# A change to a kernel

A Trainium2 kernel in raw Bass. Each change is traced through the code before it is run; then its result is given, and at the end why.

## The inputs

From the reference program:

~~~python
D_MODEL = 2048
BATCH = 1
SEQ = 512
DEPTH = 1
CHUNK = 64
Q_BLOCK = 128
EPS = 1e-6
ATT_HEADS = 8
ATT_KV_HEADS = 2
HEAD_DIM = 128
ATT_WIDTH = ATT_HEADS * HEAD_DIM
KV_WIDTH = ATT_KV_HEADS * HEAD_DIM
IDX_HEADS = 16
IDX_DIM = 64
INDEX_TOPK = 256
ROPE_THETA = 500000.0
ROPE_FRACTION = 4
SSM_GROUP_CH = 16
SSM_GROUPS = 32
SSM_WIDTH = SSM_GROUPS * SSM_GROUP_CH
SSM_STATE = 64
DT_MIN = 0.001
DT_MAX = 0.1
N_BRANCH = 2
SPLITS = (ATT_WIDTH, KV_WIDTH, KV_WIDTH, ATT_WIDTH,
          IDX_HEADS * IDX_DIM, IDX_DIM, IDX_HEADS,
          SSM_WIDTH, SSM_WIDTH,
          N_BRANCH * D_MODEL)
IN_WIDTH = sum(SPLITS)
kernel_name = "hybrid_dsa_s5_gated_merge"
_drawn_inputs = setup_inputs
def setup_inputs(seed: int = 0) -> dict:
    key = jax.random.key(seed)
    ks = jax.random.split(key, 20)
    f32 = jnp.float32
    def nrm(k, shape, scale):
        return jax.random.normal(k, shape, f32) * scale
    x = jax.random.normal(ks[0], (BATCH, SEQ, D_MODEL), f32)
    offset = jax.random.randint(ks[1], (BATCH, 1), 0, 4096, dtype=jnp.int32)
    positions = offset + jnp.arange(SEQ, dtype=jnp.int32)[None, :]
    g_norm = 1.0 + nrm(ks[2], (DEPTH, D_MODEL), 0.01)
    w_in = nrm(ks[3], (DEPTH, D_MODEL, IN_WIDTH), D_MODEL ** -0.5)
    b_merge = nrm(ks[4], (DEPTH, N_BRANCH * D_MODEL), 0.01)
    a_re = -0.5 + nrm(ks[5], (DEPTH, SSM_GROUPS, SSM_STATE), 0.01)
    a_im = (math.pi * jnp.arange(SSM_STATE, dtype=f32))[None, None, :] + nrm(ks[6], (DEPTH, SSM_GROUPS, SSM_STATE), 0.01)
    log_dt = jax.random.uniform(ks[7], (DEPTH, SSM_GROUPS), f32, math.log(DT_MIN), math.log(DT_MAX))
    ssm_b_re = nrm(ks[8], (DEPTH, SSM_GROUPS, SSM_STATE, SSM_GROUP_CH), (2 * SSM_GROUP_CH) ** -0.5)
    ssm_b_im = nrm(ks[9], (DEPTH, SSM_GROUPS, SSM_STATE, SSM_GROUP_CH), (2 * SSM_GROUP_CH) ** -0.5)
    ssm_c_re = nrm(ks[10], (DEPTH, SSM_GROUPS, SSM_GROUP_CH, SSM_STATE), SSM_STATE ** -0.5)
    ssm_c_im = nrm(ks[11], (DEPTH, SSM_GROUPS, SSM_GROUP_CH, SSM_STATE), SSM_STATE ** -0.5)
    ssm_d = nrm(ks[12], (DEPTH, SSM_GROUPS, SSM_GROUP_CH), 1.0)
    w_glu = nrm(ks[13], (DEPTH, SSM_WIDTH, SSM_WIDTH), SSM_WIDTH ** -0.5)
    b_glu = nrm(ks[14], (DEPTH, SSM_WIDTH), 0.01)
    w_att_out = nrm(ks[15], (DEPTH, ATT_WIDTH, D_MODEL), ATT_WIDTH ** -0.5)
    w_ssm_out = nrm(ks[16], (DEPTH, SSM_WIDTH, D_MODEL), SSM_WIDTH ** -0.5)
    w_out = nrm(ks[17], (DEPTH, D_MODEL, D_MODEL), D_MODEL ** -0.5)
    g_final = 1.0 + nrm(ks[18], (D_MODEL,), 0.01)
    return {"x": x, "positions": positions, "g_norm": g_norm, "w_in": w_in, "b_merge": b_merge,
            "a_re": a_re, "a_im": a_im, "log_dt": log_dt, "ssm_b_re": ssm_b_re, "ssm_b_im": ssm_b_im,
            "ssm_c_re": ssm_c_re, "ssm_c_im": ssm_c_im, "ssm_d": ssm_d, "w_glu": w_glu, "b_glu": b_glu,
            "w_att_out": w_att_out, "w_ssm_out": w_ssm_out, "w_out": w_out, "g_final": g_final}
def setup_inputs(seed=0):
    import zlib
    import numpy as np
    out = dict(_drawn_inputs(seed))
    spreads = {}
    factors = {'g_norm': 8.0,
     'b_merge': 42.529,
     'a_re': 64.0,
     'a_im': 48.168,
     'log_dt': 49.48,
     'ssm_b_re': 64.0,
     'ssm_b_im': 64.0,
     'ssm_c_re': 64.0,
     'ssm_c_im': 64.0,
     'b_glu': 64.0,
     'g_final': 32.297}
    for name, (base, spread) in spreads.items():
        noise = np.random.default_rng([zlib.crc32(name.encode()), seed]).standard_normal(out[name].shape)
        drawn = base * np.exp(spread * noise) if base else spread * noise
        out[name] = __import__('jax').numpy.asarray(drawn.astype(out[name].dtype))
    for name, factor in factors.items():
        out[name] = (out[name] * factor).astype(out[name].dtype)
    return out
~~~

## The kernel

This version passes the check below. Parts that the changes do not touch are left out, as marked.

~~~python
from contextlib import ExitStack
import concourse.bass as bass
import numpy as np
from concourse import mybir
F32 = mybir.dt.float32
F32R = mybir.dt.float32r
I32 = mybir.dt.int32
ALU = mybir.AluOpType
ACT = mybir.ActivationFunctionType
AX_X = mybir.AxisListType.X
P = 128
SEQ = 512
D = 2048
TOK = SEQ // P
KD = D // P
EPS = 1e-6
HEADS, KV_HEADS, HD = 8, 2, 128
ATT_W, KV_W = HEADS * HD, KV_HEADS * HD
IDX_HEADS, IDX_DIM, TOPK, CHUNK = 16, 64, 128, 64
THETA = 500000.0
GROUPS, GCH, STATE = 32, 16, 64
SSM_W = GROUPS * GCH
PAIRS = GROUPS // 2
QUADS = PAIRS // 4
WIDTHS = (ATT_W, KV_W, KV_W, ATT_W, IDX_HEADS * IDX_DIM, IDX_DIM, IDX_HEADS, SSM_W, SSM_W, 2 * D)
COL_Q, COL_K, COL_V, COL_AG, COL_QI, COL_KI, COL_WI, COL_U, COL_SG, COL_MERGE = (
# ... lines 27 to 34 left out
PI = float(np.pi)
INV_2PI = float(1.0 / (2.0 * np.pi))
E_BASE = 32
# ... lines 38 to 42 left out
UNIT0, TILE0 = {}, {}
_u = _t = 0
for _name, _n, _k in SEGMENTS:
    UNIT0[_name], TILE0[_name] = _u, _t
    _u, _t = _u + _n, _t + _n * _k
# ... lines 48 to 53 stand in the diff
        m, e = np.frexp(x)
        part = float(np.ldexp(np.round(m * 4096.0), e - 12))
        parts.append(part)
        x = x - part
    return parts
def constants():
    row = np.arange(P)
    freq = np.zeros((P, 6), np.float32)
    half = HD // 8
# ... lines 63 to 65 left out
    half = IDX_DIM // 8
# ... lines 67 to 74 left out
def hybrid_kernel(nc, x, positions, g_norm, w_in, b_merge, a_re, a_im, log_dt, b_re, b_im, c_re, c_im, d_skip,
                  w_glu, b_glu, w_att_out, w_ssm_out, w_out, g_final, c_cols, c_ident, c_parity, out):
    w_in_v = w_in[0].rearrange("(k p) n -> p k n", p=P)
    w_att_v = w_att_out[0].rearrange("(k p) n -> p k n", p=P)
    w_ssm_v = w_ssm_out[0].rearrange("(k p) n -> p k n", p=P)
    w_glu_v = w_glu[0].rearrange("(k p) n -> p k n", p=P)
# ... lines 81 to 86 stand in the diff
        def region(size):
            at = cursor[0]
            cursor[0] += size
            return at
        def at(name, offset, shape, dt=F32):
            return nc.alloc_sbuf_tensor_at(name, [P] + shape, dt, offset=offset)
        KB = 1024
# ... lines 94 to 97 left out
        w_lo = at("w_lo", w_at, [SLOTS, UNIT], F32R)
        w_hi = at("w_hi", region(8 * KB * SLOTS), [SLOTS, UNIT], F32R)
        uT = at("uT", region(8 * KB), [QUADS, SEQ])
# ... lines 101 to 109 stand in the diff
            size = int(np.prod(shape)) * 4
# ... lines 111 to 116 stand in the diff
        kT = take("kT", [KV_HEADS, SEQ])
# ... lines 118 to 125 stand in the diff
        vT = take("vT", [KV_HEADS, SEQ])
        pos_i = at("pos_i", o[0] - 4 * KB, [SEQ], I32)
        pos_f = at("pos_f", o[0] - 2 * KB, [SEQ])
        assert o[0] <= r1 + 32 * KB
# ... lines 130 to 138 left out
        o[0] = r2 + 16 * KB
        b_raw = take("b_raw", [2, PAIRS, GCH])
        b_bar = at("b_bar", o[0], [2, PAIRS, GCH])
        b_lo = [None, at("b_lo1", o[0] - 2 * KB, [QUADS, P], F32R)]
# ... lines 143 to 149 stand in the diff
        o[0] = r2
        prod = take("prod", [2, SEQ])
        x_ri = take("x_ri", [2, 2, SEQ])
        u_hi, u_lo = take("u_hi", [SEQ], F32R), take("u_lo", [SEQ], F32R)
# ... lines 154 to 169 left out
        assert o[0] <= r3 + 16 * KB
        a_lo = at("a_lo", r3, [HEADS, SEQ], F32R)
        s_hi = at("s_hi", r3, [QUADS, SEQ], F32R)
        s_lo = at("s_lo", r3 + 8 * KB, [QUADS, SEQ], F32R)
# ... lines 174 to 182 stand in the diff
        assert cursor[0] <= nc.sbuf_usable_end, cursor[0]
        nc.alloc_sbuf_tensor("arena", [P, (cursor[0] - nc.sbuf_base) // 4], F32)
        banks = [ctx.enter_context(nc.psum_tensor(f"bank{i}", [P, 512], F32)) for i in range(8)]
        stream_bank, pair_bank, turn_bank, sum_bank = banks[0:2], banks[2:4], banks[4:6], banks[6:8]
        def sem(name):
            return ctx.enter_context(nc.semaphore(name))
        raw_loaded = [sem(f"raw_loaded{i}") for i in range(SLOTS)]
        high_done, split_done = sem("high_done"), sem("split_done")
        tile_done, tile_free = sem("tile_done"), sem("tile_free")
        x_loaded = [sem(f"x_loaded{t}") for t in range(TOK)]
        ident_loaded, consts_loaded, g_loaded, ssm_loaded = (sem(n) for n in ("ident_loaded", "consts_loaded", "g_loaded", "ssm_loaded"))
        rstd_ready = sem("rstd_ready")
        rms_done, h_turned, h_high, h_low = (sem(n) for n in ("rms_done", "h_turned", "h_high", "h_low"))
        h_ready = sem("h_ready")
        v_step, a_step = sem("v_step"), sem("a_step")
        ang_ready, table_done = sem("ang_ready"), sem("table_done")
        kidx_ready = sem("kidx_ready")
        qidx_ready, logit_done, relu_done, acc_done = (sem(n) for n in ("qidx_ready", "logit_done", "relu_done", "acc_done"))
        wv_turned, wv_ready = sem("wv_turned"), sem("wv_ready")
        qk_ready = sem("qk_ready")
        scores_done, masked, exp_done, probs_ready, p_turned, pT_ready, pv_done, att_ready = (
            sem(n) for n in ("scores_done", "masked", "exp_done", "probs_ready", "p_turned", "pT_ready", "pv_done", "att_ready"))
        a_high, a_low = sem("a_high"), sem("a_low")
        par_go, par_done = sem("par_go"), sem("par_done")
        ssm_w_ready, ssm_w_turned, c_w_done = sem("ssm_w_ready"), sem("ssm_w_turned"), sem("c_w_done")
        bu_done, bu_used, x_ready, y_done, y_ready, gelu_done = (
            sem(n) for n in ("bu_done", "bu_used", "x_ready", "y_done", "y_ready", "gelu_done"))
        gate_ready, gate_used = sem("gate_ready"), sem("gate_used")
        s_ready, g_ready, m_high, m_low = sem("s_ready"), sem("g_ready"), sem("m_high"), sem("m_low")
        bank_taken, squares_done, final_done, stored = (sem(n) for n in ("bank_taken", "squares_done", "final_done", "stored"))
        scale_ready, rest_ready, final_rest_done = sem("scale_ready"), sem("rest_ready"), sem("final_rest_done")
        xg_ready = sem("xg_ready")
# ... lines 215 to 220 stand in the diff
                if u >= UNIT0[name]:
                    return TILE0[name] + (u - UNIT0[name] + 1) * k
            return 0
# ... lines 224 to 228 left out
        def units(name):
            n = dict((s, c) for s, c, _ in SEGMENTS)[name]
            return range(UNIT0[name], UNIT0[name] + n)
        LAST_UNIT = UNIT0["out"] + 16
        @block.sync
        def _(sp):
            def raw(slot, k):
                return w_raw[:, slot, :].rearrange("p (k n) -> p k n", k=k)
            def load(u, k, source):
                if u >= SLOTS:
                    sp.wait_ge(tile_done, tiles_through(u - SLOTS))
                sp.dma_start(raw(u % SLOTS, k), source).then_inc(raw_loaded[u % SLOTS], 16)
            def w_in_cols(col):
                return w_in_v[:, :, col:col + P]
            sp.dma_start(xt[:, 0, :], x_v[0]).then_inc(x_loaded[0], 16)
            sp.dma_start(ident[:, :], c_ident).then_inc(ident_loaded, 16)
            sp.dma_start(g_row[:, :], g_norm.to_broadcast([P, D])).then_inc(g_loaded, 16)
            for t in range(1, TOK):
                sp.dma_start(xt[:, t, :], x_v[t]).then_inc(x_loaded[t], 16)
# ... lines 248 to 250 left out
            for dst, src in ((cols[:, :], c_cols), (pos_i[:, :], positions.to_broadcast([P, SEQ]))):
                sp.dma_start(dst, src).then_inc(consts_loaded, 16)
            for i, u in enumerate(units("qidx")):
                load(u, KD, w_in_cols(COL_QI + P * i))
            with nc.allow_non_contiguous_dma(reason="one column per feature tile"):
                sp.dma_start(g_cols[:, 0:32], b_merge[0].rearrange("(c p) -> p c", p=P)).then_inc(ssm_loaded, 16)
                sp.dma_start(g_cols[:, 32:36], b_glu[0].rearrange("(c p) -> p c", p=P)).then_inc(ssm_loaded, 16)
                sp.dma_start(g_cols[:, 36:40], d_skip[0].rearrange("(q g) c -> (g c) q", q=QUADS)).then_inc(ssm_loaded, 16)
            for name, col in (("k", COL_K), ("v", COL_V), ("q", COL_Q), ("attgate", COL_AG), ("u", COL_U)):
                for i, u in enumerate(units(name)):
# ... lines 261 to 269 stand in the diff
            for i, u in enumerate(units("ssmout")):
                load(u, 4, w_ssm_v[:, :, SSM_W * i:SSM_W * (i + 1)])
            for i, u in enumerate(units("merge1")):
                load(u, KD, w_in_cols(COL_MERGE + D + EARLY * P + P * i))
            for half in range(2):
                for c in range(8):
                    load(UNIT0["out"] + 8 * half + c, 2, w_out_v[:, 2 * c:2 * c + 2, half * 1024:half * 1024 + 1024])
                if half == 0:
                    sp.wait_ge(gate_used, 2 * KD)
                    for t in range(TOK):
                        sp.dma_start(res[:, t, :], x_v[t]).then_inc(res_loaded, 16)
                    sp.wait_ge(m_low, KD)
                    sp.dma_start(g_last[:, :], g_final.rearrange("(a d) -> a d", a=1).to_broadcast([P, D])
                                 ).then_inc(gf_loaded, 16)
            for t in range(TOK):
                sp.wait_ge(final_done, t + 1)
                sp.dma_start(out_v[t][:, 0:V_COLS], res[:, t, 0:V_COLS]).then_inc(stored, 16)
                sp.wait_ge(final_rest_done, t + 1)
                sp.dma_start(out_v[t][:, V_COLS:D], res[:, t, V_COLS:D]).then_inc(stored, 16)
# ... lines 289 to 302 left out
        def _(pe):
# ... lines 304 to 353 left out
            product_high_first(stream_bank[0][0:width, :],
                               [(w_hi[:, 0, k * width:(k + 1) * width], w_lo[:, 0, k * width:(k + 1) * width], k)
                                for k in range(KD)], h_hi, h_lo).then_inc(tile_done, 1)
# ... lines 357 to 365 left out
            last.then_inc(wv_turned, 1)
            for i in range(1, 8):
                qi(1 + i, i)
            idx_items = [(b, h) for b in range(1, TOK) for h in range(IDX_HEADS)]
# ... lines 370 to 384 stand in the diff
                unit = project(name, h_hi, h_lo, KD)
                for i in range(count):
                    first = ITEMS_PER_UNIT * done
# ... lines 388 to 390 left out
                    if (name, i) == ("q", 0):
                        pe.wait_ge(wv_ready, 1)
                        pe.wait_ge(tile_free, TILE0["v"] + KV_HEADS)
# ... lines 394 to 397 left out
                        last.then_inc(wv_turned, 1)
# ... lines 399 to 438 left out
            attout = project("attout", [a_hi[:, k, :] for k in range(8)], [a_lo[:, k, :] for k in range(8)], 8)
# ... lines 440 to 463 left out
            def bu_of(j):
# ... lines 465 to 472 left out
                rows = [slice(32 * ((j + p) % 4), 32 * ((j + p) % 4) + 32) for p in (0, 1)]
# ... lines 474 to 498 left out
            for half in range(2):
                for c in range(8):
# ... lines 501 to 523 left out
                    last.then_inc(tile_done, 1)
        @block.scalar
        def _(act):
            count = [0]
            def link(ins):
                count[0] += 1
                ins.then_inc(a_step, 1)
                act.wait_ge(a_step, count[0])
            highs = [0]
            def high_through(u_last):
                for u in range(highs[0], min(u_last + 1, LAST_UNIT)):
                    n_el = KD * (IDX_DIM + IDX_HEADS) if u == 0 else UNIT
                    act.wait_ge(raw_loaded[u % SLOTS], 16 * (u // SLOTS + 1))
                    nc.scalar.activation(w_hi[:, u % SLOTS, 0:n_el], w_raw[:, u % SLOTS, 0:n_el], ACT.Copy).then_inc(high_done, 1)
                highs[0] = max(highs[0], u_last + 1)
            def copy_tile(t, dst, src, func=ACT.Copy, **kw):
# ... lines 540 to 550 stand in the diff
                if t + 1 < TOK:
                    rms_of(t + 1)
                for kq in range(4):
                    n = 4 * t + kq
                    act.wait_ge(h_turned, n + 1)
                    nc.scalar.activation(act_hi[:, 4 * kq:4 * kq + 4, t * P:(t + 1) * P],
                                         banks[n % 8][:, :].rearrange("p (k n) -> p k n", k=4), ACT.Copy).then_inc(h_high, 1)
                if t >= 1:
                    high_through(t - 1)
            act.wait_ge(tile_done, 1)
            nc.scalar.activation(k_raw[0:IDX_DIM, :], stream_bank[0][0:IDX_DIM, :], ACT.Copy).then_inc(kidx_raw, 1)
            nc.scalar.activation(w_idxT[IDX_DIM:IDX_DIM + IDX_HEADS, :], stream_bank[0][IDX_DIM:IDX_DIM + IDX_HEADS, :],
                                 ACT.Copy).then_inc(tile_free, 1)
            for w in range(2):
# ... lines 565 to 571 stand in the diff
            act.wait_ge(wv_turned, 1)
            nc.scalar.activation(w_idx[:, :, :].rearrange("p t h -> p (t h)"), turn_bank[0][:, 0:TOK * IDX_HEADS], ACT.Copy,
                                 scale=IDX_HEADS ** -0.5).then_inc(wv_ready, 1)
# ... lines 575 to 579 left out
            with nc.allow_non_contiguous_dma(reason="one column per pair of groups"):
                for g in range(2):
                    rows = slice(STATE * g, STATE * g + STATE)
                    act.dma_start(par[rows, 0, :], a_re[0].rearrange("(j g) p -> g p j", g=2)[g]).then_inc(par_loaded, 16)
                    act.dma_start(par[rows, 1, :], a_im[0].rearrange("(j g) p -> g p j", g=2)[g]).then_inc(par_loaded, 16)
# ... lines 585 to 587 left out
            for dst in [kT[:, i, :] for i in range(2)] + [vT[:, i, :] for i in range(2)] + [qT[:, i, :] for i in range(8)]:
                for item in range(ITEMS_PER_UNIT):
# ... lines 590 to 595 left out
                    nc.scalar.activation(relu[:, n % 2, 0:(b + 1) * P], pair_bank[n % 2][:, 0:(b + 1) * P], ACT.Relu,
                                         scale=IDX_DIM ** -0.5).then_inc(relu_done, 1)
# ... lines 598 to 600 left out
                if t == TILE0["q"]:
                    act.wait_ge(wv_turned, 2)
# ... lines 603 to 607 left out
            def attention_step(s):
                if s < len(items):
# ... lines 610 to 612 left out
                    nc.scalar.activation(probs[:, s % 3, 0:(b + 1) * P], probs[:, s % 3, 0:(b + 1) * P], ACT.Exp,
                                         bias=small[:, 64 + s:65 + s], scale=HD ** -0.5, accum_out=small[:, 96 + s:97 + s]
                                         ).then_inc(exp_done, 1)
                if 2 <= s < len(items) + 2:
                    i = s - 2
                    b, h = items[i]
                    act.wait_ge(p_turned, i + 1)
                    if i >= 2:
# ... lines 621 to 630 stand in the diff
                copy_tile(t, gate_a[:, i, :], stream_bank[t % 2][:, :], ACT.Silu)
                high_through(UNIT0["attgate"] + i + 2)
                if i == 2:
                    act.wait_ge(par_loaded, 6 * 16)
                    nc.scalar.activation(par[:, 3, :], par[:, 2, :], ACT.Exp).then_inc(par_done, 1)
                    act.wait_ge(par_go, 2)
# ... lines 637 to 648 stand in the diff
                    for h in range(HEADS):
# ... lines 650 to 655 stand in the diff
            for r, src in enumerate((b_re, b_im)):
                for g in range(2):
                    act.dma_start(b_raw[STATE * g:STATE * g + STATE, r, :, :],
                                  src[0].rearrange("(j g) p c -> g p j c", g=2)[g]).then_inc(bc_loaded, 16)
            for r, src in enumerate((c_re, c_im)):
                for g in range(2):
                    act.dma_start(c_nat[:, r, :, STATE * g:STATE * g + STATE],
                                  src[0].rearrange("(q g) c p -> (g c) q p", q=QUADS)).then_inc(bc_loaded, 16)
# ... lines 664 to 672 stand in the diff
                    nc.scalar.activation(c_w[:, 1, :, :].rearrange("p q n -> p (q n)"), turn_bank[1][:, :], ACT.Copy, scale=-1.0
                                         ).then_inc(c_w_done, 1)
            def gelu(q):
                act.wait_ge(y_ready, q + 1)
# ... lines 677 to 691 stand in the diff
                if j >= 2:
                    act.wait_ge(gate_used, j - 1)
                if j == 0:
                    act.wait_ge(ssm_loaded, 3 * 16)
                act.wait_ge(tile_done, t + 1)
                nc.scalar.activation(gate[:, j % 2, :], stream_bank[t % 2][:, :], ACT.Sigmoid, bias=g_cols[:, j:j + 1]
                                     ).then_inc(tile_free, 1)
# ... lines 699 to 706 stand in the diff
            act.wait_ge(x_ready, PAIRS)
            for i in range(QUADS):
                t = TILE0["ssmgate"] + i
# ... lines 710 to 716 left out
            def merge1_gate(j):
                act.wait_ge(gate_used, KD + j - 1)
                t = merge1_tile(j)
                copy_tile(t, gate[:, j % 2, :], stream_bank[t % 2][:, :], ACT.Sigmoid, bias=g_cols[:, 16 + j:17 + j])
            def high_of_merge(k):
                act.wait_ge(gate_used, KD + k + 1)
                nc.scalar.activation((s_hi if k < QUADS else act_hi)[:, k, :], ya[:, k, :], ACT.Copy).then_inc(m_high, 1)
# ... lines 724 to 737 left out
            act.wait_ge(tile_done, TILE0["out"])
# ... lines 739 to 747 left out
            for half in range(2):
                high_through(LAST_UNIT - 1 if half == 1 else UNIT0["out"] + 9)
                for t in range(TOK):
                    for c in range(2):
                        act.wait_ge(bank_taken, n + 1)
                        col = 160 + 4 * t + 2 * half + c
                        lo = half * 1024 + c * 512
                        link(nc.scalar.activation(ya[:, 0, :], res[:, t, lo:lo + 512], ACT.Square, accum_out=small[:, col:col + 1]))
# ... lines 756 to 762 stand in the diff
            scale_rest(TOK - 1)
        @block.vector
        def _(dve):
            v = nc.vector
            count = [0]
            def link(ins):
                count[0] += 1
                ins.then_inc(v_step, 1)
                dve.wait_ge(v_step, count[0])
            lows = [0]
            def low_through(u_last):
                for u in range(lows[0], min(u_last + 1, LAST_UNIT)):
                    n_el = KD * (IDX_DIM + IDX_HEADS) if u == 0 else UNIT
                    dve.wait_ge(high_done, u + 1)
                    v.tensor_tensor(w_lo[:, u % SLOTS, 0:n_el], w_raw[:, u % SLOTS, 0:n_el],
                                    w_hi[:, u % SLOTS, 0:n_el].bitcast(F32), ALU.subtract).then_inc(split_done, 1)
                lows[0] = max(lows[0], u_last + 1)
# ... lines 780 to 788 left out
            def rotate(buf, table, partner, n_rows=P, col0=0):
                n_cols = buf.shape[-1]
                t = tmp[0:n_rows, 0:n_cols]
                link(v.stream_shuffle(t, buf, partner))
# ... lines 793 to 800 stand in the diff
                    dve.wait_ge(h_high, n + 1)
                    part = (slice(None), slice(4 * kq, 4 * kq + 4), slice(t * P, (t + 1) * P))
                    v.tensor_tensor(act_lo[part], banks[n % 8][:, :].rearrange("p (k n) -> p k n", k=4),
                                    act_hi[part].bitcast(F32), ALU.subtract).then_inc(h_low, 1)
            def norm(t):
                dve.wait_ge(rms_done, t + 1)
                v.reciprocal(small[:, 4 + t:5 + t], small[:, 8 + t:9 + t]).then_inc(rstd_ready, 1)
# ... lines 808 to 811 left out
                else:
                    dve.wait_ge(xg_ready, t)
                    v.tensor_scalar(xt[:, t, :], xg[:, t - 1, :], small[:, 4 + t:5 + t], None, ALU.mult).then_inc(h_ready, 1)
# ... lines 815 to 827 left out
            for w in range(2):
                if w == 1:
                    dve.wait_ge(table_done, 2)
                link(v.tensor_scalar(ang[:, 0, :], pos_f[:, :], cols[:, 2 - 2 * w:3 - 2 * w], None, ALU.mult))
                reduce_angle(ang[:, 0, :], tmp[:, :])
                v.scalar_tensor_tensor(ang[:, 1, :], ang[:, 0, :], -1.0, ang[:, 0, :], ALU.mult, ALU.max).then_inc(ang_ready, 1)
# ... lines 834 to 837 left out
            head_partner = [(q + 16) % 32 for q in range(32)]
            dve.wait_ge(kidx_raw, 1)
            dve.wait_ge(table_done, 2)
# ... lines 841 to 849 stand in the diff
                link(rotate(raw, rot_idx, idx_partner, P, P))
                low_through(UNIT0["qidx"] + i + 2)
                for h in (2 * i, 2 * i + 1):
# ... lines 853 to 863 left out
            def add_item(n):
# ... lines 865 to 869 left out
                else:
                    ins = v.scalar_tensor_tensor(scores[b], r, w, scores[b], ALU.mult, ALU.add)
# ... lines 872 to 911 left out
            def tt(o_, a_, b_, op):
                link(v.tensor_tensor(o_, a_, b_, op))
# ... lines 914 to 935 left out
            rotors = [(p_(COS), p_(SIN))] + [(rot[:, 0, l, :], rot[:, 1, l, :]) for l in range(8)]
            for (c_, s_), (c2, s2) in zip(rotors, rotors[1:]):
                tt(p_(T1), c_, c_, ALU.mult)
                tt(p_(T2), s_, s_, ALU.mult)
# ... lines 940 to 945 stand in the diff
                if s < len(items):
                    b, h = items[s]
                    dve.wait_ge(scores_done, s + 1)
                    if s >= 3:
                        dve.wait_ge(p_turned, s - 2)
                    v.tensor_tensor_reduce(probs[:, s % 3, 0:(b + 1) * P], pair_bank[s % 2][:, 0:(b + 1) * P], biases[b], 1.0,
                                           REPLACED, ALU.add, ALU.max, small[:, 32 + s:33 + s]).then_inc(masked, 1)
# ... lines 953 to 958 stand in the diff
                    dve.wait_ge(exp_done, i + 1)
                    link(v.reciprocal(small[:, 128 + i:129 + i], small[:, 96 + i:97 + i]))
                    pr = probs[:, i % 3, 0:(b + 1) * P]
                    v.tensor_scalar(pr, pr, small[:, 128 + i:129 + i], None, ALU.mult).then_inc(probs_ready, 1)
                if s >= 3:
# ... lines 964 to 966 left out
                    if b == 0:
                        dve.wait_ge(tile_free, TILE0["attgate"] + h + 1)
                    ga = gate_a[:, h, b * P:(b + 1) * P]
                    v.tensor_tensor(ga, sum_bank[i % 2][:, 0:P], ga, ALU.mult).then_inc(att_ready, 1)
                if s in low_after:
                    low_through(low_after[s])
            for h in range(HEADS):
# ... lines 974 to 981 stand in the diff
                tt(b_bar[:, r, :, :], b_raw[:, r, :, :], spread(p_(CR), GCH), ALU.mult)
                tt(t_b, b_raw[:, 1 - r, :, :], spread(p_(CI), GCH), ALU.mult)
                tt(b_bar[:, r, :, :], b_bar[:, r, :, :], t_b, op)
            for r in range(2):
# ... lines 986 to 1012 stand in the diff
                v.scalar_tensor_tensor(uT[:, q, :], uT[:, q, :], g_cols[:, 36 + q:37 + q], sum_bank[q % 2][:, :],
                                       ALU.mult, ALU.add).then_inc(y_ready, 1)
            def mark(ins):
# ... lines 1016 to 1030 stand in the diff
            low_through(UNIT0["merge0"] + 1)
            dve.wait_ge(tile_done, TILE0["merge0"])
            for r in range(2):
# ... lines 1034 to 1086 stand in the diff
            low_through(UNIT0["ssmgate"] + 2)
            y_of_quad(QUADS - 1)
            def split_s(k, ready):
                link(v.tensor_copy(s_hi[:, k, :], uT[:, k, :]))
                v.tensor_tensor(s_lo[:, k, :], uT[:, k, :], s_hi[:, k, :].bitcast(F32), ALU.subtract).then_inc(ready, 1)
# ... lines 1092 to 1095 left out
            for n_, seg, gate_ in ((0, "ssmgate", gate_s), (1, "glu", gate_glu)):
                for k in range(QUADS):
                    dve.wait_ge(tile_free, TILE0[seg] + k + 1)
# ... lines 1099 to 1157 left out
~~~

## The check

Each version is built for the chip and then run in the instruction-level simulator with its race detector on. The run must end, and the outputs must be finite and agree with the reference within bounds. A version can fail by a data race, a semaphore race, a deadlock, NaN or inf, wrong values, a read of memory that it has not written, or a refusal by the build. The simulator fills memory that was never written with NaN and refuses most reads of bytes that still belong to an earlier tile.

## Change 1, to the kernel above

~~~diff
--- before.py
+++ after.py
@@ -48,6 +48,8 @@
 ITEMS_PER_UNIT = 4
 ATT_STEPS = {("attgate", 6): range(0, 5), ("attgate", 7): range(5, 10),
              ("u", 0): range(10, 18), ("u", 1): range(18, 27), ("u", 2): range(27, 35)}
+E_LEVELS = range(5, 9)
+E_POINTS = {("u", 3): range(35, 40), ("attout", 0): range(40, 48), ("attout", 1): range(48, 56), ("attout", 2): range(56, 65)}
 def split12(x):
     parts = []
     for _ in range(3):
@@ -81,6 +83,7 @@
     w_out_v = w_out[0].rearrange("(k p) n -> p k n", p=P)
     x_v = x[0].rearrange("(t p) d -> t p d", p=P)
     out_v = out[0].rearrange("(t p) d -> t p d", p=P)
+    e_dram = nc.dram_tensor("e_tables", (PAIRS, P, 2, SEQ), F32).ap()
     with ExitStack() as ctx:
         base = -(-nc.sbuf_base // 32) * 32
         cursor = [base]
@@ -101,9 +104,12 @@
         ident = at("ident", region(KB // 2), [P])
         cols = at("cols", region(32), [6])
         g_cols = at("g_cols", region(160), [40])
-        small = at("small", region(KB), [256])
+        small = at("small", region(960), [240])
         par = at("par", region(18 * 64), [18, PAIRS])
-        rot = at("rot", region(KB), [2, 8, PAIRS])
+        rot_at = region(KB)
+        rot = at("rot", rot_at, [2, 8, PAIRS])
+        w_idx = at("w_idx", rot_at, [TOK, IDX_HEADS])
+        cursor[0] = -(-cursor[0] // 128) * 128
         r1 = region(32 * KB)
         o = [r1]
         def take(name, shape, dt=F32):
@@ -111,6 +117,9 @@
             here = o[0]
             o[0] += size
             return at(name, here, shape, dt)
+        e_base = at("e_base", r1 + 18 * KB, [2, PAIRS, E_BASE])
+        e_prod = at("e_prod", r1 + 22 * KB, [2, SEQ // 2])
+        e_temp = at("e_temp", r1 + 22 * KB, [2, PAIRS, E_BASE // 2])
         rot_idx = take("rot_idx", [2, SEQ])
         rot_head = take("rot_head", [2, SEQ])
         kidx_hi = take("kidx_hi", [SEQ], F32R)
@@ -118,8 +127,7 @@
         w_idxT = at("w_idxT", o[0], [SEQ])
         v_tok = take("v_tok", [TOK, KV_W])
         tmp = take("tmp", [SEQ])
-        kidx_lo = take("kidx_lo", [SEQ], F32R)
-        w_idx = take("w_idx", [TOK, IDX_HEADS])
+        kidx_lo = take("kidx_lo", [2, SEQ], F32R)
         relu = at("relu", o[0], [2, SEQ])
         k_raw = at("k_raw", o[0], [SEQ])
         pT = take("pT", [2, SEQ])
@@ -143,7 +151,6 @@
         b_hi = take("b_hi", [2, QUADS, P], F32R)
         c_w = at("c_w", o[0], [2, QUADS, P])
         b_blk = take("b_blk", [2, QUADS, 4, 2, GCH])
-        e_base = at("e_base", o[0], [2, PAIRS, E_BASE])
         c_nat = take("c_nat", [2, QUADS, P])
         parity = take("parity", [P])
         assert o[0] <= r2 + 32 * KB
@@ -174,9 +181,9 @@
         o[0] = r3
         e_tab = take("e_tab", [2, 2, SEQ])
         prod2 = take("prod2", [2, SEQ])
-        e_prod = take("e_prod", [2, SEQ // 2])
         b_lo[0] = take("b_lo0", [QUADS, P], F32R)
         r4 = region(4 * KB)
+        e_made = [at("e_made0", r1 + 28 * KB, [2, SEQ]), at("e_made1", r4, [2, SEQ])]
         gate = at("gate", r4, [2, SEQ])
         ang = at("ang", r4, [2, SEQ])
         q_raw = at("q_raw", r4, [2, SEQ])
@@ -215,6 +222,7 @@
         res_loaded, gf_loaded, bank_done = sem("res_loaded"), sem("gf_loaded"), sem("bank_done")
         kidx_raw, nmax_ready, bc_loaded, par_loaded = (sem(n) for n in ("kidx_raw", "nmax_ready", "bc_loaded", "par_loaded"))
         b_split, u_high, u_low, e_grown, e_scaled = (sem(n) for n in ("b_split", "u_high", "u_low", "e_grown", "e_scaled"))
+        e_stored, e_loaded = sem("e_stored"), [sem(f"e_loaded{i}") for i in range(2)]
         block = ctx.enter_context(nc.Block())
         def tiles_through(u):
             for name, n, k in reversed(SEGMENTS):
@@ -261,9 +269,20 @@
                     load(u, KD, w_in_cols(col + P * i))
             for i, u in enumerate(units("attout")):
                 load(u, 8, w_att_v[:, :, 2 * P * i:2 * P * (i + 1)])
-            for name, col in (("merge0", COL_MERGE), ("ssmgate", COL_SG)):
-                for i, u in enumerate(units(name)):
-                    load(u, KD, w_in_cols(col + P * i))
+            def load_e(j):
+                if j >= 2:
+                    sp.wait_ge(x_ready, j - 1)
+                else:
+                    sp.wait_ge(tile_done, TILE0["merge0"])
+                sp.dma_start(e_tab[:, j % 2, :, :], e_dram[j]).then_inc(e_loaded[j % 2], 16)
+            sp.wait_ge(e_stored, 16 * PAIRS)
+            for n, u in enumerate([*units("merge0"), *units("ssmgate")]):
+                load(u, KD, w_in_cols(COL_MERGE + P * n if n < KD else COL_SG + P * (n - KD)))
+                if n == 2:
+                    load_e(0)
+                    load_e(1)
+                if 4 <= n < PAIRS + 2:
+                    load_e(n - 2)
             load(UNIT0["glu"], 4, w_glu_v)
             for i, u in enumerate(units("merge1_first")):
                 load(u, KD, w_in_cols(COL_MERGE + D + P * i))
@@ -370,15 +389,14 @@
             def indexer_item(n):
                 b, h = idx_items[n]
                 if n == 0:
-                    pe.wait_ge(kidx_ready, 2)
+                    pe.wait_ge(kidx_ready, 4)
                 if b == 1 and h % 2 == 0:
                     pe.wait_ge(qidx_ready, h // 2 + 1)
                 if n >= 2:
                     pe.wait_ge(relu_done, n - 1)
-                rows = slice(IDX_DIM * (h % 2), IDX_DIM * (h % 2) + IDX_DIM)
                 q, keys = q_parts(h)[:, (b - 1) * P:b * P], slice(0, (b + 1) * P)
                 nc.tensor.matmul(pair_bank[n % 2][:, keys], q, kidx_hi[:, keys], start=True, stop=False)
-                nc.tensor.matmul(pair_bank[n % 2][:, keys], q[rows], kidx_lo[rows, keys], start=False, stop=True
+                nc.tensor.matmul(pair_bank[n % 2][:, keys], q, kidx_lo[:, h % 2, keys], start=False, stop=True
                                  ).then_inc(logit_done, 1)
             done = 0
             for name, count in (("k", 2), ("v", 2), ("q", 8)):
@@ -540,11 +558,11 @@
                 act.wait_ge(tile_done, t + 1)
                 nc.scalar.activation(dst, src, func, **kw).then_inc(tile_free, 1)
             act.wait_ge(par_go, 1)
-            link(nc.scalar.activation(small[:, 252:253], small[:, 250:251], ACT.Sqrt))
+            link(nc.scalar.activation(small[:, 238:239], small[:, 236:237], ACT.Sqrt))
             def rms_of(t):
                 act.wait_ge(x_loaded[t], 16)
                 link(nc.scalar.activation(square[:, :], xt[:, t, :], ACT.Square, accum_out=small[:, t:t + 1]))
-                nc.scalar.activation(small[:, 8 + t:9 + t], small[:, t:t + 1], ACT.Sqrt, bias=small[:, 250:251], scale=1.0 / D
+                nc.scalar.activation(small[:, 8 + t:9 + t], small[:, t:t + 1], ACT.Sqrt, bias=small[:, 236:237], scale=1.0 / D
                                      ).then_inc(rms_done, 1)
             rms_of(0)
             for t in range(TOK):
@@ -565,7 +583,7 @@
                 table = (rot_idx, rot_head)[w]
                 act.wait_ge(ang_ready, w + 1)
                 nc.scalar.activation(table[:, 1, :], ang[:, 0, :], ACT.Sin, scale=cols[:, 3 - 2 * w:4 - 2 * w]).then_inc(table_done, 1)
-                nc.scalar.activation(table[:, 0, :], ang[:, 1, :], ACT.Sin, scale=-1.0, bias=small[:, 251:252]).then_inc(table_done, 1)
+                nc.scalar.activation(table[:, 0, :], ang[:, 1, :], ACT.Sin, scale=-1.0, bias=small[:, 237:238]).then_inc(table_done, 1)
             act.wait_ge(table_done, 4)
             copy_tile(1, q_raw[:, 0, 0:SEQ - P], stream_bank[1][:, 0:SEQ - P])
             high_through(3)
@@ -621,10 +639,21 @@
                         act.wait_ge(pv_done, i - 1)
                     nc.scalar.activation(pT[:, i % 2, 0:(b + 1) * P], turn_bank[i % 2][:, 0:(b + 1) * P], ACT.Copy
                                          ).then_inc(pT_ready, 1)
+            def e_point(n):
+                if n % len(E_LEVELS) == 0 and n:
+                    j = n // len(E_LEVELS) - 1
+                    act.wait_ge(e_grown, 5 * (j + 1))
+                    act.dma_start(e_dram[j], e_made[j % 2][:, :, :]).then_inc(e_stored, 16)
+                if n < len(E_LEVELS) * PAIRS:
+                    j, l = n // len(E_LEVELS), E_LEVELS[n % len(E_LEVELS)]
+                    act.wait_ge(e_grown, n + j + 1)
+                    nc.scalar.activation(e_prod[:, :, 0:2 ** l], e_made[j % 2][:, :, 0:2 ** l], ACT.Copy, scale=rot[:, 1, l - 1, j:j + 1]
+                                         ).then_inc(e_scaled, 1)
             for i in range(HEADS):
                 steps = ATT_STEPS.get(("attgate", i), ())
                 for s in steps:
                     attention_step(s)
+                    e_point(s)
                     if s == steps[3 * len(steps) // 4]:
                         high_through(UNIT0["attgate"] + i + 2)
                 t = TILE0["attgate"] + i
@@ -637,12 +666,13 @@
                     nc.scalar.activation(par[:, 5, :], par[:, 4, :], ACT.Exp).then_inc(par_done, 1)
                     act.wait_ge(par_go, 3)
                     nc.scalar.activation(par[:, 9, :], par[:, 8, :], ACT.Sin).then_inc(par_done, 1)
-                    nc.scalar.activation(par[:, 11, :], par[:, 10, :], ACT.Sin, scale=-1.0, bias=small[:, 251:252]
+                    nc.scalar.activation(par[:, 11, :], par[:, 10, :], ACT.Sin, scale=-1.0, bias=small[:, 237:238]
                                          ).then_inc(par_done, 1)
             for i in range(QUADS):
                 steps = ATT_STEPS.get(("u", i), ())
                 for s in steps:
                     attention_step(s)
+                    e_point(s)
                     if s == steps[3 * len(steps) // 4]:
                         high_through(UNIT0["u"] + i + 2)
                 if i == QUADS - 1:
@@ -650,6 +680,8 @@
                         act.wait_ge(att_ready, 24 + h + 1)
                         nc.scalar.activation(a_hi[:, h, :], gate_a[:, h, :], ACT.Copy).then_inc(a_high, 1)
                     high_through(UNIT0["u"] + i + 2)
+                    for n in E_POINTS["u", i]:
+                        e_point(n)
                 t = TILE0["u"] + i
                 copy_tile(t, uT[:, i, :], stream_bank[t % 2][:, :])
             act.wait_ge(a_low, HEADS)
@@ -664,9 +696,13 @@
             act.dma_start(parity[:, :], c_parity).then_inc(bc_loaded, 16)
             for i in range(16):
                 t = TILE0["attout"] + i
+                if i == 14:
+                    act.wait_ge(e_stored, 16 * PAIRS)
                 copy_tile(t, ya[:, i, :], stream_bank[t % 2][:, :])
                 if i % 2 == 0:
                     high_through(UNIT0["attout"] + i // 2 + 2)
+                    for n in E_POINTS.get(("attout", i // 2), ()):
+                        e_point(n)
                 if i == 11:
                     act.wait_ge(ssm_w_turned, 1)
                     nc.scalar.activation(c_w[:, 0, :, :].rearrange("p q n -> p (q n)"), turn_bank[0][:, :], ACT.Copy)
@@ -677,15 +713,8 @@
                 nc.scalar.activation(uT[:, q, :], uT[:, q, :], ACT.Gelu_apprx_tanh).then_inc(gelu_done, 1)
             def u_high_part(q):
                 nc.scalar.activation(u_hi[:, :], uT[:, q, :], ACT.Copy).then_inc(u_high, 1)
-            def e_scale(j):
-                for i in range(4):
-                    n = E_BASE << i
-                    act.wait_ge(e_grown, 5 * j + i + 1)
-                    nc.scalar.activation(e_prod[:, :, 0:n], e_tab[:, j % 2, :, 0:n], ACT.Copy, scale=rot[:, 1, 4 + i, j:j + 1]
-                                         ).then_inc(e_scaled, 1)
             act.wait_ge(tile_done, TILE0["merge0"])
             u_high_part(0)
-            e_scale(0)
             for j in range(KD):
                 t = TILE0["merge0"] + j
                 high_through(UNIT0["merge0"] + j + 2)
@@ -699,8 +728,6 @@
                 if j % 4 == 3 and j + 1 < PAIRS:
                     act.wait_ge(bu_done, j + 1)
                     u_high_part((j + 1) // 4)
-                if j + 1 < PAIRS:
-                    e_scale(j + 1)
                 if j >= 6 and (j - 6) % 4 == 0:
                     gelu((j - 6) // 4)
             high_through(UNIT0["ssmgate"] + 2)
@@ -756,7 +783,7 @@
                         n += 1
                     if half == 1:
                         link(nc.scalar.activation(ya[:, 1, 0:4], small[:, 160 + 4 * t:164 + 4 * t], ACT.Copy, accum_out=small[:, 180 + t:181 + t]))
-                        nc.scalar.activation(small[:, 184 + t:185 + t], small[:, 180 + t:181 + t], ACT.Sqrt, bias=small[:, 250:251],
+                        nc.scalar.activation(small[:, 184 + t:185 + t], small[:, 180 + t:181 + t], ACT.Sqrt, bias=small[:, 236:237],
                                              scale=1.0 / D).then_inc(squares_done, 1)
                         if t:
                             scale_rest(t - 1)
@@ -793,8 +820,8 @@
                 link(v.tensor_tensor(t, t, table[0:n_rows, 1, col0:col0 + n_cols], ALU.mult))
                 link(v.tensor_tensor(buf, buf, table[0:n_rows, 0, col0:col0 + n_cols], ALU.mult))
                 return v.tensor_tensor(buf, buf, t, ALU.add)
-            link(v.memset(small[:, 250:251], EPS))
-            v.memset(small[:, 251:252], PI / 2).then_inc(par_go, 1)
+            link(v.memset(small[:, 236:237], EPS))
+            v.memset(small[:, 237:238], PI / 2).then_inc(par_go, 1)
             def low_of_h(t):
                 for kq in range(4):
                     n = 4 * t + kq
@@ -841,9 +868,10 @@
             link(rotate(k_raw[0:IDX_DIM, :], rot_idx, idx_partner, IDX_DIM))
             for rows in (slice(0, IDX_DIM), slice(IDX_DIM, P)):
                 link(v.tensor_copy(kidx_hi[rows, :], k_raw[0:IDX_DIM, :]))
-            for rows in (slice(0, IDX_DIM), slice(IDX_DIM, P)):
-                v.tensor_tensor(kidx_lo[rows, :], k_raw[0:IDX_DIM, :], kidx_hi[0:IDX_DIM, :].bitcast(F32), ALU.subtract
+            for half, rows in enumerate((slice(0, IDX_DIM), slice(IDX_DIM, P))):
+                v.tensor_tensor(kidx_lo[rows, half, :], k_raw[0:IDX_DIM, :], kidx_hi[0:IDX_DIM, :].bitcast(F32), ALU.subtract
                                 ).then_inc(kidx_ready, 1)
+                v.memset(kidx_lo[rows, 1 - half, :].bitcast(F32), 0.0).then_inc(kidx_ready, 1)
             for i in range(8):
                 dve.wait_ge(tile_free, TILE0["qidx"] + i + 1)
                 raw = q_raw[:, i % 2, 0:SEQ - P]
@@ -940,6 +968,36 @@
                 tt(c2, p_(T1), p_(T2), ALU.subtract)
                 link(v.scalar_tensor_tensor(s2, c_, 2.0, s_, ALU.mult, ALU.mult))
             low_through(UNIT0["attgate"] + 6)
+            def spread(col, n_):
+                return col.unsqueeze(2).to_broadcast([P, PAIRS, n_])
+            link(v.memset(e_base[:, 0, :, 0:1], 1.0))
+            link(v.memset(e_base[:, 1, :, 0:1], 0.0))
+            for l in range(5):
+                n_ = 2 ** l
+                er, ei = e_base[:, 0, :, 0:n_], e_base[:, 1, :, 0:n_]
+                rr, ri = spread(rotors[l][0], n_), spread(rotors[l][1], n_)
+                ta, tb = e_temp[:, 0, :, 0:n_], e_temp[:, 1, :, 0:n_]
+                tt(ta, er, rr, ALU.mult)
+                tt(tb, ei, ri, ALU.mult)
+                tt(e_base[:, 0, :, n_:2 * n_], ta, tb, ALU.subtract)
+                tt(ta, er, ri, ALU.mult)
+                tt(tb, ei, rr, ALU.mult)
+                tt(e_base[:, 1, :, n_:2 * n_], ta, tb, ALU.add)
+            dve.wait_ge(wv_turned, 2)
+            def e_point(n):
+                if n:
+                    j, l = (n - 1) // len(E_LEVELS), E_LEVELS[(n - 1) % len(E_LEVELS)]
+                    n_, rr = 2 ** l, rotors[l][0][:, j:j + 1]
+                    er, ei = e_made[j % 2][:, 0, :], e_made[j % 2][:, 1, :]
+                    dve.wait_ge(e_scaled, n)
+                    v.scalar_tensor_tensor(er[:, n_:2 * n_], er[:, 0:n_], rr, e_prod[:, 1, 0:n_], ALU.mult, ALU.subtract)
+                    v.scalar_tensor_tensor(ei[:, n_:2 * n_], ei[:, 0:n_], rr, e_prod[:, 0, 0:n_], ALU.mult, ALU.add
+                                           ).then_inc(e_grown, 1)
+                if n % len(E_LEVELS) == 0 and n < len(E_LEVELS) * PAIRS:
+                    j = n // len(E_LEVELS)
+                    if j >= 2:
+                        dve.wait_ge(e_stored, 16 * (j - 1))
+                    v.tensor_copy(e_made[j % 2][:, :, 0:E_BASE], e_base[:, :, j, :]).then_inc(e_grown, 1)
             low_after = {1: 28, 4: 29, 9: 30, 17: 31, 25: 32, 34: 33}
             items = [(b, h) for b in range(TOK) for h in range(HEADS)]
             for s in range(len(items) + 3):
@@ -953,6 +1011,7 @@
                     dve.wait_ge(masked, s + 1)
                     v.tensor_scalar(small[:, 64 + s:65 + s], small[:, 32 + s:33 + s], -(HD ** -0.5), None, ALU.mult
                                     ).then_inc(nmax_ready, 1)
+                e_point(s)
                 if 1 <= s <= len(items):
                     i = s - 1
                     b, h = items[i]
@@ -974,8 +1033,11 @@
                 dve.wait_ge(a_high, h + 1)
                 v.tensor_tensor(a_lo[:, h, :], gate_a[:, h, :], a_hi[:, h, :].bitcast(F32), ALU.subtract).then_inc(a_low, 1)
             low_through(UNIT0["u"] + 5)
-            def spread(col, n_):
-                return col.unsqueeze(2).to_broadcast([P, PAIRS, n_])
+            for n in E_POINTS["u", 3]:
+                e_point(n)
+            low_through(UNIT0["attout"] + 2)
+            for n in E_POINTS["attout", 0]:
+                e_point(n)
             dve.wait_ge(bc_loaded, 9 * 16)
             t_b = b_blk[:, 0, :, :, 0:1, :].rearrange("p q a b c -> p (q a b) c")
             for r, op in ((0, ALU.subtract), (1, ALU.add)):
@@ -986,27 +1048,17 @@
                 for g in range(2):
                     dst = b_blk[:, r, :, :, g:g + 1, :].rearrange("p q a b c -> p (q a b) c")
                     link(v.tensor_scalar(dst, b_bar[:, r, :, :], cols[:, 4 + g:5 + g], None, ALU.mult))
-            low_through(UNIT0["attout"] + 2)
             par_b = parity[:, :].unsqueeze(1).to_broadcast([P, QUADS, P])
             link(v.tensor_tensor(c_nat[:, 0, :, :], c_nat[:, 0, :, :], par_b, ALU.mult))
             v.tensor_tensor(c_nat[:, 1, :, :], c_nat[:, 1, :, :], par_b, ALU.mult).then_inc(ssm_w_ready, 1)
+            for i in (1, 2):
+                low_through(UNIT0["attout"] + i + 2)
+                for n in E_POINTS["attout", i]:
+                    e_point(n)
             low_through(UNIT0["attout"] + 7)
             dve.wait_ge(ssm_w_turned, 1)
             for r in range(2):
                 link(v.tensor_copy(b_hi[:, r, :, :].rearrange("p q n -> p (q n)"), pair_bank[r][:, :]))
-            link(v.memset(e_base[:, 0, :, 0:1], 1.0))
-            link(v.memset(e_base[:, 1, :, 0:1], 0.0))
-            for l in range(5):
-                n_ = 2 ** l
-                er, ei = e_base[:, 0, :, 0:n_], e_base[:, 1, :, 0:n_]
-                rr, ri = spread(rotors[l][0], n_), spread(rotors[l][1], n_)
-                ta, tb = b_raw[:, 0, :, 0:n_], b_raw[:, 1, :, 0:n_]
-                tt(ta, er, rr, ALU.mult)
-                tt(tb, ei, ri, ALU.mult)
-                tt(e_base[:, 0, :, n_:2 * n_], ta, tb, ALU.subtract)
-                tt(ta, er, ri, ALU.mult)
-                tt(tb, ei, rr, ALU.mult)
-                tt(e_base[:, 1, :, n_:2 * n_], ta, tb, ALU.add)
             def y_of_quad(q):
                 dve.wait_ge(ssm_loaded, 3 * 16)
                 dve.wait_ge(y_done, 4 * q + 4)
@@ -1016,15 +1068,6 @@
                 count[0] += 1
                 ins.then_inc(v_step, 1)
                 return count[0]
-            def e_start(j):
-                v.tensor_copy(e_tab[:, j % 2, :, 0:E_BASE], e_base[:, :, j, :]).then_inc(e_grown, 1)
-            def e_double(j, l):
-                n_, rr = 2 ** l, rotors[l][0][:, j:j + 1]
-                er, ei = e_tab[:, j % 2, 0, :], e_tab[:, j % 2, 1, :]
-                dve.wait_ge(e_scaled, 4 * j + l - 4)
-                v.scalar_tensor_tensor(er[:, n_:2 * n_], er[:, 0:n_], rr, e_prod[:, 1, 0:n_], ALU.mult, ALU.subtract)
-                v.scalar_tensor_tensor(ei[:, n_:2 * n_], ei[:, 0:n_], rr, e_prod[:, 0, 0:n_], ALU.mult, ALU.add
-                                       ).then_inc(e_grown, 1)
             def u_low_part(q):
                 dve.wait_ge(u_high, q + 1)
                 v.tensor_tensor(u_lo[:, :], uT[:, q, :], u_hi[:, :].bitcast(F32), ALU.subtract).then_inc(u_low, 1)
@@ -1034,53 +1077,41 @@
                 v.tensor_tensor(b_lo[r][:, :, :].rearrange("p q n -> p (q n)"), pair_bank[r][:, :],
                                 b_hi[:, r, :, :].rearrange("p q n -> p (q n)").bitcast(F32), ALU.subtract).then_inc(b_split, 1)
             u_low_part(0)
-            e_start(0)
-            for l in range(5, 9):
-                e_double(0, l)
             p0, p1, p2, p3 = prod[:, 0, :], prod[:, 1, :], prod2[:, 0, :], prod2[:, 1, :]
             zr, zi = p0, p2
             for j in range(PAIRS):
                 er, ei = e_tab[:, j % 2, 0, :], e_tab[:, j % 2, 1, :]
                 br, bi = (pair_bank, turn_bank)[j % 2][0][:, :], (pair_bank, turn_bank)[j % 2][1][:, :]
-                nxt = j + 1 < PAIRS
-                dve.wait_ge(e_grown, 5 * (j + 1))
+                dve.wait_ge(e_loaded[j % 2], 16 * (j // 2 + 1))
                 dve.wait_ge(bu_done, j + 1)
                 v.tensor_tensor(p0, br, er, ALU.mult)
                 v.tensor_tensor(p1, bi, ei, ALU.mult)
                 v.tensor_tensor(p2, bi, er, ALU.mult)
                 v.tensor_tensor(p3, br, ei, ALU.mult).then_inc(bu_used, 1)
                 low_through(UNIT0["merge0"] + j + 2)
-                if nxt:
-                    e_start(j + 1)
-                if nxt and j % 4 == 3:
+                if j + 1 < PAIRS and j % 4 == 3:
                     u_low_part((j + 1) // 4)
                 dve.wait_ge(bu_used, j + 1)
                 v.tensor_tensor(zr, p0, p1, ALU.add)
                 a = mark(v.tensor_tensor(zi, p2, p3, ALU.subtract))
                 dve.wait_ge(tile_free, TILE0["merge0"] + j + 1)
                 v.tensor_tensor(ya[:, j, :], ya[:, j, :], gate[:, j % 2, :], ALU.mult).then_inc(gate_used, 1)
-                if nxt:
-                    e_double(j + 1, 5)
                 dve.wait_ge(v_step, a)
                 mag = p_(MAG)[:, j:j + 1].to_broadcast([P, SEQ])
-                v.tensor_tensor_scan(zr, mag, zr, 0.0, ALU.mult, ALU.add)
-                a = mark(v.tensor_tensor_scan(zi, mag, zi, 0.0, ALU.mult, ALU.add))
-                if nxt:
-                    e_double(j + 1, 6)
+                a = mark(v.tensor_tensor_scan(zr, mag, zr, 0.0, ALU.mult, ALU.add))
+                b = mark(v.tensor_tensor_scan(zi, mag, zi, 0.0, ALU.mult, ALU.add))
                 dve.wait_ge(v_step, a)
                 v.tensor_tensor(p1, zr, er, ALU.mult)
-                v.tensor_tensor(p3, zi, ei, ALU.mult)
+                dve.wait_ge(v_step, b)
+                a = mark(v.tensor_tensor(p3, zi, ei, ALU.mult))
                 v.tensor_tensor(p0, zr, ei, ALU.mult)
-                a = mark(v.tensor_tensor(p2, zi, er, ALU.mult))
-                if nxt:
-                    e_double(j + 1, 7)
-                dve.wait_ge(v_step, a)
+                b = mark(v.tensor_tensor(p2, zi, er, ALU.mult))
                 if j >= 2:
                     dve.wait_ge(y_done, j - 1)
+                dve.wait_ge(v_step, a)
                 v.tensor_tensor(x_ri[:, j % 2, 0, :], p1, p3, ALU.subtract)
+                dve.wait_ge(v_step, b)
                 v.tensor_tensor(x_ri[:, j % 2, 1, :], p0, p2, ALU.add).then_inc(x_ready, 1)
-                if nxt:
-                    e_double(j + 1, 8)
                 if j >= 5 and j % 4 == 1:
                     y_of_quad(j // 4 - 1)
                 dve.wait_ge(x_ready, j + 1)
~~~

### Trace

**Step 1, the diff in order.**
- `E_LEVELS` 5..8 and `E_POINTS` 35..64 are added, with DRAM `e_dram` of shape (16, P, 2, 512).
- `small` shrinks to 240 columns. `w_idx` moves onto `rot`, and the cursor is aligned to 128.
- `e_base`, `e_prod` and `e_temp` move into r1, and `kidx_lo` doubles. In r3 `e_prod` goes and `b_lo0` moves down. `e_made` lies at r1+28K and at r4.
- New semaphores are `e_stored` and `e_loaded[2]`.
- SP merges two load loops, waits on `e_stored`, and adds `load_e`.
- PE uses a full-row `kidx_lo` and waits for `kidx_ready` 4.
- ACT moves the EPS and PI/2 columns to 236/237. `e_point` scales and stores, and a wait is added at attout i=14. `e_scale` is removed.
- DVE zeroes half of `kidx_lo` and builds `e_base` early. `e_point` replaces `e_start`/`e_double`, and the pair loop waits on `e_loaded` with two marks.

**Step 2, r1 in bytes.** The takes give `rot_idx` 0-4K, `rot_head` 4-8K, `kidx_hi` 8-10K, `kT` 10-14K, `v_tok` 14-18K, `tmp` 18-20K, `kidx_lo` 20-24K, `pT`/`relu` 24-28K and `vT` 28-32K. The assertion allows 32K, which is met exactly. `e_base` covers 18-22K (`tmp` and half of `kidx_lo`), `e_prod`/`e_temp` cover 22-24K, and `e_made0` covers `vT`.

**Step 3, is `vT` still read when `e_made0` is written?** PE's second `last.then_inc(wv_turned, 1)` follows the transposes of V. DVE has `dve.wait_ge(wv_turned, 2)` before its first copy. The `kidx_lo` readers feed `logit_done`, relu and then DVE's `add_item`. The loop that calls it is left out, but it precedes the attention masks made from its scores. `tmp` is DVE's own buffer, behind linked operations. That order holds.

**Step 4, `kidx_lo` values.** Half 0 writes rows 0:64 of index 0 and zeroes rows 0:64 of index 1. Half 1 writes rows 64:128 of index 1 and zeroes rows 64:128 of index 0. With `h % 2` as index, the full-row product equals the old half-row one. The increments total 4, matching `kidx_ready, 4`.

**Step 5, `e_grown` and `e_scaled` counts.** DVE n=0 copies, giving grown 1, and ACT n=0 waits for 1. DVE n=1 waits for scaled 1, giving grown 2, and ACT n=1 waits for 2. DVE n=4 doubles (5) and copies j=1 (6). ACT n=4 waits for 5, stores j=0, then waits for 4+1+1=6. The end is n=64: 64 doublings plus 16 copies make 80, and ACT waits for 5·16=80. The `e_prod` rewrite always follows a `e_grown` value that covers DVE's read.

**Step 6, can the new ACT–DVE coupling lock?** DVE `e_point(s)` needs ACT `e_point(s-1)`, and ACT `e_point(s)` needs DVE `e_point(s)`, placed after `nmax_ready`. `low_after[4]=29` needs ACT's high part issued at s=3, after `e_point(3)`, which DVE has passed. s=9, 17, 25 and 34 have their high parts at s=8, 16, 24 and 33. For attout 0, ACT does `high_through(attout+2)` and then points 40..47, while DVE does `low_through(attout+2)` and then the same points. Points 48..55 and 56..64 pair with attout+3 and attout+4. No cycle shows.

**Step 7, the SP queue.** `sp.wait_ge(e_stored, 256)` needs the store at n=64, which ACT reaches at attout i=4. Only at i=12 does ACT need merge0 unit 0. In the pair loop DVE at pair j needs load n=j+2, while `load_e(j)` for j≥2 comes after that load and waits for `x_ready` j-1. For j=15 that is n=17 and `x_ready` 14. The merged columns switch at n=16. No cycle here either.

**Step 8, `e_tab` reuse.** `load_e(2)` waits for `x_ready` 1, so pair 0's reads of slot 0 are over. `e_loaded[0]` is then already consumed at 16, and pair 2 waits for 32. The two load semaphores never have two transfers in flight. The first loads overlay `a_lo`, and `tile_done, TILE0["merge0"]` covers PE's attout reads.

**Step 9, the pair loop.** `a` marks the zr scan and `b` the zi scan. p1 waits for a, and p3 waits for b. p0 overwrites zr after p1's read, and p2 overwrites zi after p3's read. `x_ri` part 0 waits for p3's mark, and part 1 for p2's mark. Values are kept.

**Step 10, is `e_made` reuse ordered by one `e_stored`?** Each store is `act.dma_start(e_dram[j], e_made[j % 2]...).then_inc(e_stored, 16)`. DVE, before refilling slot j%2, does `dve.wait_ge(e_stored, 16 * (j - 1))`.
- ACT at n=4 issues store 0 from `e_made0` and goes on without waiting for it.
- DVE at n=8 performs the last doubling of table 1, raising `e_grown` to 10. Then j=2, so it waits for `e_stored` ≥ 16 and copies into `e_made0`.
- ACT at n=8 waits only for `e_grown` ≥ 10, then issues store 1 with another +16 on `e_stored`.

Does anything hold store 1 until store 0 has landed, or until DVE's wait is over? ACT's first `e_stored` wait is at attout i=14. The `e_grown` 10 increment stands before DVE's wait. So stores 0 and 1 can both be in flight while DVE waits for 16.

**Step 11, does queue order rescue it?** Both stores are on ACT's queue. The Trainium skill's DMA page states that completion is not FIFO per issuing engine, that two transfers in flight sharing one semaphore can satisfy a threshold with the later one's increments, and that each in-flight slot needs its own semaphore. Up to 16 partial increments from the two stores can therefore meet the wait. The same shape recurs at j=3 (≥32 with stores 0..2 issued) and up to j=15 (≥224). The visible printed multi-transfer semaphores, such as `par_loaded` 6·16, `bc_loaded` 9·16 and `ssm_loaded` 3·16, are waited on at totals, and `x_loaded` and `raw_loaded` are split. Only this wait takes a partial count. The consequence behind it is an overwrite of `e_made0` while store 0 reads it.

**Step 12, remaining places.** `gate` at r4 is first written in merge0, after ACT's total `e_stored` wait. `b_lo0` at r3+12K is written after attout, and `s_lo` overwrites it only after the last y. `w_idx` on `rot` is read by the indexer before the rotors are made, though the lines between are left out. Apart from the moved columns 236 to 238, printed `small` columns stay below 236; some are left out.

**Step 13, weighing.** Layout, values, counts and progress close. The open fault is the intermediate `e_stored` threshold, first at n=8. Its increments come from two unordered stores, and this is structural rather than schedule-dependent. The ambiguous wait is met before any data overlap that it would permit, so a semaphore race is the forecast. The residual chance lies in the detector treating one queue's completions as ordered.

Verdict before the run: it fails with a semaphore race (chance of passing: 22 in 100).

### Result

The version failed with a semaphore race.

~~~text
SemaphoreRace: Activation (I-6502) increments semaphore 180:e_stored from 16 to 32 and is not ordered after DVE (I-8328)'s wait for it >= 16, which can be met by Activation (I-6466) (incremented it to 16) and also by this update: on hardware the wait may pass after either.
~~~

## Trying a fix

Steps 10 and 11 found this. Activation I-6466 is store 0, raising `e_stored` to 16. I-6502 is store 1, raising it to 32, unordered after DVE I-8328's wait for 16 at `j` = 2. Each `e_made` slot needs its own semaphore, and both total waits must follow.

~~~diff
--- before.py
+++ after.py
@@ -223,5 +223,5 @@
         kidx_raw, nmax_ready, bc_loaded, par_loaded = (sem(n) for n in ("kidx_raw", "nmax_ready", "bc_loaded", "par_loaded"))
         b_split, u_high, u_low, e_grown, e_scaled = (sem(n) for n in ("b_split", "u_high", "u_low", "e_grown", "e_scaled"))
-        e_stored, e_loaded = sem("e_stored"), [sem(f"e_loaded{i}") for i in range(2)]
+        e_stored, e_loaded = ([sem(f"{n}{i}") for i in range(2)] for n in ("e_stored", "e_loaded"))
         block = ctx.enter_context(nc.Block())
         def tiles_through(u):
@@ -276,5 +276,6 @@
                     sp.wait_ge(tile_done, TILE0["merge0"])
                 sp.dma_start(e_tab[:, j % 2, :, :], e_dram[j]).then_inc(e_loaded[j % 2], 16)
-            sp.wait_ge(e_stored, 16 * PAIRS)
+            for s in e_stored:
+                sp.wait_ge(s, 8 * PAIRS)
             for n, u in enumerate([*units("merge0"), *units("ssmgate")]):
                 load(u, KD, w_in_cols(COL_MERGE + P * n if n < KD else COL_SG + P * (n - KD)))
@@ -644,5 +645,5 @@
                     j = n // len(E_LEVELS) - 1
                     act.wait_ge(e_grown, 5 * (j + 1))
-                    act.dma_start(e_dram[j], e_made[j % 2][:, :, :]).then_inc(e_stored, 16)
+                    act.dma_start(e_dram[j], e_made[j % 2][:, :, :]).then_inc(e_stored[j % 2], 16)
                 if n < len(E_LEVELS) * PAIRS:
                     j, l = n // len(E_LEVELS), E_LEVELS[n % len(E_LEVELS)]
@@ -698,5 +699,6 @@
                 t = TILE0["attout"] + i
                 if i == 14:
-                    act.wait_ge(e_stored, 16 * PAIRS)
+                    for s in e_stored:
+                        act.wait_ge(s, 8 * PAIRS)
                 copy_tile(t, ya[:, i, :], stream_bank[t % 2][:, :])
                 if i % 2 == 0:
@@ -997,5 +999,5 @@
                     j = n // len(E_LEVELS)
                     if j >= 2:
-                        dve.wait_ge(e_stored, 16 * (j - 1))
+                        dve.wait_ge(e_stored[j % 2], 16 * (j // 2))
                     v.tensor_copy(e_made[j % 2][:, :, 0:E_BASE], e_base[:, :, j, :]).then_inc(e_grown, 1)
             low_after = {1: 28, 4: 29, 9: 30, 17: 31, 25: 32, 34: 33}
~~~

Before refill j, slot j % 2 has had j // 2 stores, so the wait counts all of them: 16 at j = 2 and 3, 112 at j = 14 and 15. The slot's next store needs `e_grown` 5(j+1), raised after that wait, so it cannot meet the wait early. Each semaphore ends at 128, as both total waits ask. One semaphore more is used. The main risk is an overlay fault in left-out lines that the race hid; it weighs less than the closed order. Chance of passing: 84 in 100.

The patched version passed the check.

The pass confirms that one semaphore per slot closes the race in the simulator, not on a chip, since the patched version was not run there. The patch cures the fault and gives up no overlap: both slots' stores may still be in flight. "Each `e_made` slot needs its own semaphore" is too strong: ACT waiting for `e_stored` >= 16·j before store j would also order the increments, at the cost of that overlap. No other printed place needs mending.

## Why change 1 failed

The message reports an increment that can meet a wait and is not ordered after it. An increment that the wait did not count is safe when it is ordered after the wait, or after the increments that the wait counted; store 1's is ordered after neither. Before the change there was no store, so no refill had to wait for one: the tables grew in `e_tab`, handed between DVE and ACT by `e_grown` and `e_scaled`.

A chip is exposed too. By the Trainium skill's DMA page, engine completions of a later transfer can fill a threshold on a shared semaphore. The `tensor_copy` could then overwrite `e_made0` while store 0 still reads it. How often that happens was not run.

The trace in hindsight. The forecast of a semaphore race was right. Step 10 decided it and holds, and so does the completion rule of step 11. Step 11's "Only this wait takes a partial count" is too wide: the waits on `e_loaded` and `raw_loaded` also take partial counts, but there the next transfer on the same semaphore is ordered after the wait. Step 3 rested in part on the unprinted `add_item` loop, and step 12 on unprinted lines for `w_idx` and `small`. The patched version keeps the layout, zeroed halves, `e_grown` and `e_scaled` counts and `e_loaded` scheme of steps 2 to 9, so its pass settles those doubts for the simulator only. The residual doubt in step 13, that one queue's completions might be taken as ordered, is answered by the message: they are not.

To carry over. When a change adds a wait for a running total on a semaphore that several DMAs raise, check that each increment which the wait does not count is ordered after the wait or after the increments that it counts. Being on one issuing queue does not order the completions.
